# A change to a kernel

A Trainium2 kernel in raw Bass. Each change is traced through the code before it is run; then its result is given, and at the end why.

## The inputs

From the reference program:

~~~python
D_MODEL = 1024
BATCH = 1
SEQ = 512
DEPTH = 1
DEC_BATCH = 1
DEC_SEQ = 64
PAST_LEN = 512
CHUNK = 64
SSM_WIDTH = D_MODEL
SSM_GROUP = 16
SSM_GROUPS = SSM_WIDTH // SSM_GROUP
SSM_STATE = 64
N_HEADS = 16
HEAD_DIM = 64
N_KV_HEADS = 4
Q_PER_KV = N_HEADS // N_KV_HEADS
ATT_WIDTH = N_HEADS * HEAD_DIM
KV_WIDTH = N_KV_HEADS * HEAD_DIM
WINDOW = 128
WIN_CHUNKS = WINDOW // CHUNK
N_MEM = 256
X_HEADS = 4
X_HEAD_DIM = D_MODEL // X_HEADS
X_WIDTH = X_HEADS * X_HEAD_DIM
D_FF = 4 * D_MODEL
EPS = 1e-6
NEG_INF = -1e30
OFF_Q = SSM_WIDTH
OFF_K = OFF_Q + ATT_WIDTH
OFF_V = OFF_K + KV_WIDTH
OFF_GS = OFF_V + KV_WIDTH
OFF_GA = OFF_GS + D_MODEL
IN_WIDTH = OFF_GA + D_MODEL
kernel_name = "hybrid_s5_swa_streaming_step"
~~~

The reference program's inputs, by name, type and shape:

~~~text
x_prompt: float32 [1, 512, 1024]
x_sample: float32 [1, 64, 1024]
mem_prompt: float32 [1, 256, 1024]
cache_win_k: float32 [1, 1, 128, 4, 64]
cache_win_v: float32 [1, 1, 128, 4, 64]
state_ssm_re: float32 [1, 1, 64, 64]
state_ssm_im: float32 [1, 1, 64, 64]
cache_mem_k: float32 [1, 1, 256, 4, 256]
cache_mem_v: float32 [1, 1, 256, 4, 256]
norm_mix_pre: float32 [1, 1024]
norm_mix_post: float32 [1, 1024]
w_in: float32 [1, 1024, 4608]
ssm_a_re: float32 [1, 64, 64]
ssm_a_im: float32 [1, 64, 64]
ssm_log_dt: float32 [1, 64]
ssm_b_re: float32 [1, 64, 64, 16]
ssm_b_im: float32 [1, 64, 64, 16]
ssm_c_re: float32 [1, 64, 16, 64]
ssm_c_im: float32 [1, 64, 16, 64]
ssm_d: float32 [1, 1024]
w_glu: float32 [1, 1024, 1024]
attn_sinks: float32 [1, 16]
p_ssm: float32 [1, 1024, 1024]
p_att: float32 [1, 1024, 1024]
w_out: float32 [1, 1024, 1024]
norm_x_pre: float32 [1, 1024]
norm_x_post: float32 [1, 1024]
norm_mem: float32 [1, 1024]
w_xq: float32 [1, 1024, 1024]
w_xk: float32 [1, 1024, 1024]
w_xv: float32 [1, 1024, 1024]
w_xo: float32 [1, 1024, 1024]
norm_ff_pre: float32 [1, 1024]
norm_ff_post: float32 [1, 1024]
w_ff1: float32 [1, 1024, 4096]
w_ff2: float32 [1, 4096, 1024]
~~~

## The kernel

This version passes the check below. Parts that the changes do not touch are left out, as marked.

~~~python
import math
from contextlib import ExitStack
import concourse.bass as bass
from concourse import mybir
F32 = mybir.dt.float32
F32R = mybir.dt.float32r
I32 = mybir.dt.int32
ACT = mybir.ActivationFunctionType
ALU = mybir.AluOpType
AX = mybir.AxisListType
P = 128
D = 1024
KT = D // P
TP, TS = 512, 64
TT = TP + TS
# ... lines 16 to 22 left out
SB = 4
NB = TT // SB
NBP = TP // SB
PB = 4
# ... lines 27 to 40 left out
class Chain:
    def __init__(self, eng, sem):
        self.eng, self.sem, self.base, self.k, self.i, self.per = eng, sem, 0, 0, None, 0
# ... lines 44 to 47 left out
    def enter(self, i, first, per):
        self.base += self.k - first * per
        self.k, self.i, self.per, self.first = 0, i, per, first
# ... lines 51 to 54 left out
def build(nc, a):
    ds = bass.ds
    ctx = ExitStack()
    with ctx:
        def at(off, name, shape, dt=F32):
            with ExitStack() as s:
                if off:
                    s.enter_context(nc.sbuf_tensor(f"below_{name}", [P, off // 4], F32))
                return s.enter_context(nc.sbuf_tensor(name, shape, dt))
# ... lines 64 to 68 left out
        S0 = Z0 + 20 * TT * 4
# ... lines 70 to 75 left out
        cidx = at(1376, "cidx", [P, NB])
        cmask = at(1952, "cmask", [P, NB])
# ... lines 78 to 94 left out
        wraw = [at(W0 + s * 4096, f"wraw{s}", [P, KT, P]) for s in range(2)] + [at(S0 + 32768, "wraw2", [P, KT, P])] + \
# ... lines 96 to 108 left out
        st5 = at(Q0 + 24576, "st5", [PAIRS, 5, P])
        vecs = at(Q0 + 27136, "vecs", [64, P])
        off = [S0]
        def nxt(name, shape, dt=F32):
            n = 4
            for s in shape[1:]:
                n *= s
            r = at(off[0], name, shape, dt)
            off[0] += (n + 31) // 32 * 32
            return r
        btab = nxt("btab", [P, 2, 16, PAIRS])
        ctab = nxt("ctab", [P, 2, PAIRS, 16])
        pw = nxt("pw", [P, 2, 5, PAIRS])
        xm = nxt("xm", [P, 2, SB, PB, 32])
        zm = [nxt("zm0", [P, 2, PB, SB + 1, 32])]
        gmix = at(S0 + 4096, "gmix", [P, D])
        dz = at(off[0], "dz", [P, 32, PAIRS])
        xt = nxt("xt", [P, 2, SB, P])
        toep = [nxt("toep0", [P, P])]
        rho = [nxt("rho0", [P, PB, NB])]
        prod = nxt("prod", [P, 2, PB, SB + 1, 16])
        braw = at(off[0], "braw", [PAIRS, 2, P, 16])
        rot = nxt("rot", [P, 4, PB, NB])
        hs = nxt("hs", [P, 2, PB, NB + 1])
        er, ei = ([nxt(f"{n}0", [P, PB, NB])] for n in ("er", "ei"))
        turns = nxt("turns", [P, PB, NB])
        assert off[0] <= S0 + 52700, off[0] - S0
        off[0] = X0
        zm.append(nxt("zm1", [P, 2, PB, SB + 1, 32]))
        zm.append(nxt("zm2", [P, 2, PB, SB + 1, 32]))
        toep.append(nxt("toep1", [P, P]))
        for n, l in (("rho", rho), ("er", er), ("ei", ei)):
            l.append(nxt(f"{n}1", [P, PB, NB]))
        assert off[0] <= A0
        fb = at(N0 + 4 * TT * 4, "fb", [P, 2, SB, PAIRS])
        npwi = at(N0 + 4 * TT * 4 + 1024, "npwi", [P, 5, PAIRS])
        thl = at(N0 + 4 * TT * 4 + 1664, "thl", [P, 3, PAIRS])
# ... lines 146 to 152 stand in the diff
        disti = at(N0 + 2 * TT * 4, "disti", [P, 192], I32)
        slope = at(4416, "slope", [P, 8])
        off[0] = S0
        cv = nxt("cv", [P, KV])
        ck = nxt("ck", [P, KV])
        ks = nxt("ks", [P, 2, 192])
        inv = nxt("inv", [P, 4, P])
        kout = nxt("kout", [P, 2, KV])
        fout = nxt("fout", [PAIRS, 4, P])
        pta = [nxt(f"pta{b}", [P, 8, P]) for b in range(2)]
        ptb = [nxt(f"ptb{b}", [P, 4, P]) for b in range(2)]
        rdenx = nxt("rdenx", [P, 8, HD])
        cidi = at(S0, "cidi", [P, NB], I32)
        m1 = at(Q0, "m1", [P, KT, TT])
        eH = at(X0, "eH", [P, KT, 4 * CH], F32R)
        bH = at(S0, "bH", [P, KT, TT], F32R)
        bL = at(S0 + KT * TT * 4, "bL", [P, KT, TT], F32R)
        gate = at(S0 + 36864, "gate", [P, 2, TT])
        gsig = at(S0 + 36864 + 2 * TT * 4, "gsig", [P, 2, TT])
        mmH = at(K0, "mmH", [P, KT, NMEM], F32R)
        mmL = at(S0 + 36864, "mmL", [P, KT, NMEM], F32R)
        memr = [at(X0 + i * 4096, f"memr{i}", [P, D]) for i in range(2)]
        memn = [at(X0 + 8192 + i * 4096, f"memn{i}", [P, D]) for i in range(2)]
        uH = at(S0, "uH", [P, KT, TT + TS], F32R)
        uL = at(S0 + KT * (TT + TS) * 4, "uL", [P, KT, TP], F32R)
        mk = at(S0, "mk", [P, 2, D])
        mv = at(S0 + 8192, "mv", [P, 2, D])
        mkT = at(S0 + 16384, "mkT", [P, KT, NMEM])
        smk = at(S0 + 24576, "smk", [P, 2, D])
        smkT = at(K0, "smkT", [P, KT, NMEM])
        smv = at(N0, "smv", [P, 2, D])
        xq = at(Z0, "xq", [P, KT, TT])
        mvH = at(S0 + 24576, "mvH", [P, 2, D], F32R)
        mvL = at(S0 + 8192, "mvL", [P, 2, D], F32R)
        pch = at(S0 + 40960, "pch", [P, 4, NMEM])
        pt_at = ((X0, X0 + 4096), (X0 + 8192, X0 + 12288), (S0 + 32768, S0 + 36864))
        ptH = [at(o[0], f"ptH{i}", [P, 2, TP], F32R) for i, o in enumerate(pt_at)]
        ptL = [at(o[1], f"ptL{i}", [P, 2, TP], F32R) for i, o in enumerate(pt_at)]
        pcs = at(S0, "pcs", [P, 2, NMEM])
        ptcs = at(S0 + 4096, "ptcs", [P, 2, 2, P])
        oT = at(Z0, "oT", [P, 4, D])
        xT = at(Q0, "xT", [P, 4, D])
        oh_w = at(X0 + 12288, "oh_w", [P, 2, 512])
        oh = at(S0 + 40960, "oh", [P, 2, 512])
        xh = at(S0 + 46080, "xh", [P, D])
        fH = at(A0, "fH", [P, KT, TT + TS], F32R)
        fL = at(A0 + KT * (TT + TS) * 4, "fL", [P, KT, TP], F32R)
        g1 = at(N0, "g1", [P, D])
        g2 = at(N0 + 4096, "g2", [P, D])
        g3 = at(X0, "g3", [P, D])
        g4 = at(X0 + 4096, "g4", [P, D])
        gff = at(S0 + 36864, "gff", [P, D])
        comb = at(Q0 + 8192, "comb", [P, 4, 4 * P])
        s_at = (X0, X0 + 9216, Z0 + 34816)
        sumH = [at(o, f"sumH{i}", [P, 4, HT], F32R) for i, o in enumerate(s_at)]
        sumL = [at(o + 4608, f"sumL{i}", [P, 4, HT], F32R) for i, o in enumerate(s_at)]
        stmp = at(Z0 + 34816 + 4608, "stmp", [P, 4, HT])
        p_1 = at(N0 + 9216, "p_1", [P, HT])
        p_16 = at(N0 + 10368, "p_16", [P, HT])
        p_165 = at(S0 + 50176, "p_165", [P, HT])
        ndump = [at(X0 + 8192, "ndump0", [P, D]), at(X0 + 12288, "ndump1", [P, D])]
        half_s = [[at(X0 + 16384, "h00", [P, 512]), at(S0 + 50176, "h01", [P, 512])],
                  [at(N0, "h10", [P, 512]), at(N0 + 2048, "h11", [P, 512])]]
        dump = at(S0, "dump", [P, 10, 512])
        s1 = at(N0, "s1", [P, 4, 512])
# ... lines 218 to 223 stand in the diff
        def early_slabs(half):
            return q4[:, :, 0:4, half * CH:half * CH + CH]
        def early(tile, half):
            return tile[:, :, 0:4 * CH].rearrange("p (r h) (n q) -> p h r n q", h=2, q=CH)[:, half]
        def late(tile, k):
            return tile[:, k, 4 * CH:].rearrange("p (n q) -> p n q", q=CH)
        Y0, T0 = 2 * NB, 3 * NB
        v_slot = [sp_[:, :, c * NB:(c + 1) * NB] for c in range(2)]
        y_slot = sp_[:, :, Y0:Y0 + NB]
        def by_time(ap):
            return ap.rearrange("p (s c) -> p c s", s=SB)
        def sem(name):
            return ctx.enter_context(nc.semaphore(name))
        x_loaded = [sem(f"x_loaded{i}") for i in range(5)]
        v_read = sem("v_read")
        vecs_loaded = sem("vecs_loaded")
        gmix_loaded = sem("gmix_loaded")
        st5_loaded = sem("st5_loaded")
        c_loaded = sem("c_loaded")
        b_loaded = sem("b_loaded")
        w_loaded = [sem(f"w_loaded{s}") for s in range(5)]
        gate_stored = [sem(f"gate_stored{s}") for s in range(2)]
        gate_loaded = [sem(f"gate_loaded{s}") for s in range(2)]
        cache_loaded = sem("cache_loaded")
        sink_loaded = sem("sink_loaded")
        mem_loaded = [sem(f"mem_loaded{s}") for s in range(2)]
        smk_loaded = sem("smk_loaded")
        smv_loaded = sem("smv_loaded")
        stored = sem("stored")
        state_stored = sem("state_stored")
        mem_stored = sem("mem_stored")
        wh_done = sem("wh_done")
        wl_done = sem("wl_done")
        gemm_done = sem("gemm_done")
        evac_act = sem("evac_act")
        evac_dve = sem("evac_dve")
        in_h = sem("in_h")
        in_l = sem("in_l")
        raw_ready = sem("raw_ready")
        const_ready = sem("const_ready")
        ones_ready = sem("ones_ready")
        dt_ready = sem("dt_ready")
        xr_ready = sem("xr_ready")
        xnt_ready = sem("xnt_ready")
        xnt_ps = sem("xnt_ps")
        xh_done = sem("xh_done")
        xl_done = sem("xl_done")
        g_ps = sem("g_ps")
        g_cp = sem("g_cp")
        st_ps = sem("st_ps")
        st_cp = sem("st_cp")
        disc_v = sem("disc_v")
        disc_a = sem("disc_a")
        coef_ready = sem("coef_ready")
        tab_ready = sem("tab_ready")
        x_tab = sem("x_tab")
# ... lines 280 to 285 stand in the diff
        trig_ready = sem("trig_ready")
        e_ready = sem("e_ready")
        v_ps = sem("v_ps")
        h_ready = sem("h_ready")
        y_ps = sem("y_ps")
        y_evac = sem("y_evac")
        gelu_done = sem("gelu_done")
        fin_ps = sem("fin_ps")
        fin_cp = sem("fin_cp")
        va_ps = sem("va_ps")
        va_cp = sem("va_cp")
        bias_ready = sem("bias_ready")
        dist_ready = sem("dist_ready")
        kx_ready = sem("kx_ready")
        s_ps = sem("s_ps")
        s_read = sem("s_read")
        m_ready = sem("m_ready")
        p_ready = sem("p_ready")
        es_ready = sem("es_ready")
        pt_ps = sem("pt_ps")
        pta_cp = sem("pta_cp")
        ptb_cp = sem("ptb_cp")
        o_ps = sem("o_ps")
        rden_ready = sem("rden_ready")
        rdenx_ready = sem("rdenx_ready")
        sc_cleared = sem("sc_cleared")
        inv_ps = sem("inv_ps")
        inv_cp = sem("inv_cp")
        att_done = sem("att_done")
        eh_ready = sem("eh_ready")
        el_ready = sem("el_ready")
        gsig_ready = sem("gsig_ready")
        mn_ready = sem("mn_ready")
        mm_ps = sem("mm_ps")
        mmh_done = sem("mmh_done")
        mml_done = sem("mml_done")
        memr_used = sem("memr_used")
        kvt_ps = sem("kvt_ps")
# ... lines 324 to 466 left out
        def _(sp):
# ... lines 468 to 591 left out
                    sp.dma_start(x2_away[:], xT[:]).then_inc(x2_stored, 16)
                for j in range(8):
                    c, i = j // 4, j % 4
                    t = T_FF + 8 + 16 * q + j
                    if q and j < 2:
                        sp.wait_ge(wl_done, operand_at(q, 2, "RB1"))
                        sp.wait_ge(comb_ready, comb_at(q, 2, "T4"))
                    else:
                        sp.wait_ge(wl_done, slot_free(t))
                    if q == QUARTERS - 1 and j == 4:
                        sp.wait_ge(wl_done, operand_at(q, 3, "T4"))
                        sp.dma_start(xT[:], x2_away[:]).then_inc(x2_back, 16)
                    sp.dma_start(wraw[j % 2][:].rearrange("p (k a) c -> p k (a c)", k=2),
                                 w_ff2[:, 8 * q + 2 * i:8 * q + 2 * i + 2, 512 * c:512 * c + 512]).then_inc(w_loaded[j % 2], 16)
            for u in range(4):
                if u == 1:
                    sp.wait_ge(yh_ready, 1)
                    sp.dma_start(a["y_sample"][0], oh[0:TS].rearrange("p c x -> p (c x)")).then_inc(stored, 16)
                for n, c in enumerate((slice(0, D),) if u < 3 else (slice(0, D // 2), slice(D // 2, D))):
                    sp.wait_ge(y_ready, u + 1 + n)
                    sp.dma_start(a["y_prompt"][0][u * P:(u + 1) * P, c], oT[:, u, c]).then_inc(stored, 16)
            sp.wait_ge(stored, 16 * 8)
            sp.wait_ge(state_stored, 16 * 8)
            sp.wait_ge(mem_stored, 16 * 2)
        @block.gpsimd
        def _(pool):
            seq = Chain(pool, pool_seq)
            g = nc.gpsimd
            g.iota(cidi[:, 0:NBP], pattern=[[1, NBP]], base=0, channel_multiplier=0)
            seq(g.iota(cidi[:, NBP:NB], pattern=[[1, NB - NBP]], base=0, channel_multiplier=0))
            seq(g.tensor_copy(cidx[:], cidi[:]))
            seq(g.tensor_scalar(cmask[:], cidx[:], 1.0, 0.0, ALU.min, ALU.add))
            seq(g.memset(ident[:], 0.0))
            g.affine_select(out=ident[:], in_=ident[:], compare_op=ALU.not_equal, fill=1.0, base=0,
                            pattern=[[-1, P]], channel_multiplier=1).then_inc(const_ready, 1)
            for j in range(2):
                r = slice(64 * j, 64 * j + 64)
                seq(g.iota(disti[r, :], pattern=[[-1, 192]], base=2 * CH, channel_multiplier=1))
# ... lines 630 to 635 stand in the diff
                return ap.unsqueeze(len(ap.shape)).broadcast_to(shape)
            def phase_args(m):
                sh = [P, PB, NB]
                th = bk(thl[:, 0, ds(PB * m, PB)], sh)
                tl = bk(thl[:, 1, ds(PB * m, PB)], sh)
                ci = cidx[:].unsqueeze(1).broadcast_to(sh)
                e0 = earg[:, 0].rearrange("p (j c) -> p j c", j=PB)
                e1 = earg[:, 1].rearrange("p (j c) -> p j c", j=PB)
                g.tensor_tensor(e1, ci, tl, ALU.mult)
                seq(g.tensor_tensor(e0, ci, th, ALU.mult))
                pool.wait_ge(turns_ready, m + 1)
                seq(g.tensor_tensor(e0, e0, turns[:], ALU.subtract))
                g.tensor_tensor(e0, e0, e1, ALU.add).then_inc(earg_ready, 1)
            def in_table(m):
                pool.wait_ge(tab_ps, m)
                sh = [P, PB, SB, 16]
                for c, (f0, f1, op) in enumerate(((0, 1, ALU.subtract), (1, 0, ALU.add))):
                    for i, (f, b) in enumerate(((f0, 0), (f1, 1))):
                        fa = fb[:, f, :, ds(PB * m, PB)].rearrange("p s j -> p j s").unsqueeze(3).broadcast_to(sh)
                        ba = btab[:, b, :, ds(PB * m, PB)].rearrange("p k j -> p j k").unsqueeze(2).broadcast_to(sh)
                        last = g.tensor_tensor(prod[:, i, :, 0:SB, :], fa, ba, ALU.mult)
                    seq(last)
                    for h in range(2):
                        r = slice(64 * h, 64 * h + 64)
                        seq(g.tensor_tensor(xm[r, c, :, :, 16 * h:16 * h + 16].rearrange("p s j k -> p j s k"), prod[r, 0, :, 0:SB, :],
                                            prod[r, 1, :, 0:SB, :], op))
            def out_table(m):
                if m >= 3:
                    pool.wait_ge(y_ps, m - 2)
                zb = zm[m % 3]
                sh = [P, PB, SB + 1, 16]
                sets = (((pw[:, 0], 0), (pw[:, 1], 1), ALU.subtract), ((npwi[:], 0), (pw[:, 0], 1), ALU.subtract))
                for c, (f0, f1, op) in enumerate(sets):
                    for i, (f, b) in enumerate((f0, f1)):
                        fa = f[:, :, ds(PB * m, PB)].rearrange("p s j -> p j s").unsqueeze(3).broadcast_to(sh)
                        ca = ctab[:, b, ds(PB * m, PB), :].unsqueeze(2).broadcast_to(sh)
                        last = g.tensor_tensor(prod[:, i], fa, ca, ALU.mult)
                    seq(last)
                    for h in range(2):
                        r = slice(64 * h, 64 * h + 64)
# ... lines 676 to 680 left out
            def e_table(m):
# ... lines 682 to 684 left out
                e0 = earg[:, 0].rearrange("p (j c) -> p j c", j=PB)
                e1 = earg[:, 1].rearrange("p (j c) -> p j c", j=PB)
# ... lines 687 to 693 left out
            for m in range(PAIRS // PB):
# ... lines 695 to 702 left out
            pool.wait_ge(evac_act, 20)
            pool.wait_ge(h_ready, 7)
            for half in range(2):
                there = slice(64 - 64 * half, 128 - 64 * half)
# ... lines 707 to 713 left out
            for half in range(2):
                there = slice(64 - 64 * half, 128 - 64 * half)
                g.tensor_copy(ksx[64 * half:64 * half + 64], ks[there]).then_inc(kx_ready, 1)
# ... lines 717 to 765 left out
        def _(act):
# ... lines 767 to 821 left out
            def evac_z(t, j):
                act.wait_ge(gemm_done, t + 1)
                if 8 <= t < 16:
# ... lines 825 to 827 left out
                    last.then_inc(evac_act, 1)
                elif t < 2:
                    u = z[:, t, :].rearrange("p (s c) -> p c s", s=SB)
                    s_.activation(u[:, 0:64], gp[:, t, 0:256].rearrange("p (c s) -> p c s", s=SB), ACT.Copy)
                    s_.activation(u[:, 64:NB], gp[:, 2 + t, 0:320].rearrange("p (c s) -> p c s", s=SB), ACT.Copy) \
                      .then_inc(evac_act, 1)
                elif t < 8:
                    s_.activation(z[:, t, :].rearrange("p (s h c) -> p h c s", s=SB, h=2),
                                  result(j).rearrange("p h (c s) -> p h c s", s=SB), ACT.Copy).then_inc(evac_act, 1)
                else:
                    s_.activation(halves(z[:, t, :]), result(j), ACT.Copy).then_inc(evac_act, 1)
            def whole_turns(m):
                act.wait_ge(earg_ready, m) if m else act.wait_ge(thl_ready, 1)
                for j in range(PB):
                    last = s_.activation(turns[:, j, :], cidx[:], ACT.Identity, bias=magic[:, 0:1],
                                         scale=thl[:, 0, PB * m + j:PB * m + j + 1])
                seq(last)
                s_.activation(turns[:], turns[:], ACT.Identity, bias=magic[:, 1:2]).then_inc(turns_ready, 1)
            def trig(m):
                act.wait_ge(earg_ready, m + 1)
                if m >= 2:
                    act.wait_ge(h_ready, m - 1)
                for j in range(PB):
                    s_.activation(rho[m % 2][:, j, :], cmask[:], ACT.Copy, scale=thl[:, 2, PB * m + j:PB * m + j + 1])
                seq(s_.activation(earg[:, 1], earg[:, 0], ACT.Abs))
                s_.activation(er[m % 2][:].rearrange("p j c -> p (j c)"), earg[:, 1], ACT.Sin, scale=-TWO_PI, bias=halfpi[:, 0:1])
                s_.activation(earg[:, 1], earg[:, 1], ACT.Sin, scale=-math.pi, bias=halfpi[:, 0:1])
                s_.activation(earg[:, 0], earg[:, 0], ACT.Sin, scale=math.pi).then_inc(trig_ready, 1)
            for t in range(8):
                split_h(t + AHEAD, t + AHEAD)
                if t == 0:
                    evac_z(0, 0)
                    evac_z(1, 1)
                    act.wait_ge(st_ps, 1)
                    s_.activation(dz[:, 0:5, :], sp_[:, 3, 0:160].rearrange("p (i r) -> p i r", i=5), ACT.Copy).then_inc(st_cp, 1)
                    act.wait_ge(g_ps, 1)
                    s_.activation(gains[:], sp_[:, 2, 0:64], ACT.Copy).then_inc(g_cp, 1)
                if t == 1:
                    act.wait_ge(st_ps, 2)
                    for c in range(2):
                        for q in range(2):
                            src = sp_[0:64, 2 * c + q, :].rearrange("p (r g k) -> p g r k", g=2, k=16)
                            for h in range(2):
                                last = s_.activation(ctab[64 * h:64 * h + 64, c, 16 * q:16 * q + 16, :], src[:, h], ACT.Copy)
                    last.then_inc(st_cp, 1)
                    act.wait_ge(st_cp, 2)
                    s_.activation(dz[:, 5], dz[:, 2], ACT.Exp).then_inc(disc_a, 1)
                if t == 2:
                    act.wait_ge(st_ps, 3)
                    s_.activation(btab[:].rearrange("p c k r -> p c (k r)"), sp_[:, 0:2, :], ACT.Copy).then_inc(st_cp, 1)
                    act.wait_ge(disc_v, 1)
                    s_.activation(dz[:, 10], dz[:, 6], ACT.Exp)
                    s_.activation(thl[:, 2], dz[:, 6], ACT.Exp, scale=4.0)
                    s_.activation(dz[:, 11], dz[:, 8], ACT.Sin, scale=0.5)
# ... lines 882 to 898 stand in the diff
                    act.wait_ge(gate_stored[j % 2], 8 * (n - j % 2))
                s_.activation(halves(sq[:, j % 2]), result(j), ACT.Copy).then_inc(evac_act, 1)
                act.wait_ge(evac_act, t + 1)
                act.dma_start(gates[ds(n, 1)].rearrange("o p c -> p (o c)"), sq[:, j % 2]).then_inc(gate_stored[j % 2], 16)
            def z_out(t):
                if t < 20:
                    evac_z(t, t)
                else:
                    evac_gate(t, t, t - 20)
            def ssm_step(m):
                for i, t in enumerate(SSM_SLABS[m]):
                    split_h(t + AHEAD, t + AHEAD)
                    z_out(t)
                    if i == 0 and m < 6:
                        whole_turns(m + 2)
                    if i == 1 and m < 7:
                        xt_copy(m + 1)
                if m < 6:
                    trig(m + 2)
            for t in range(8, 12):
                split_h(t + AHEAD, t + AHEAD)
                z_out(t)
                if t == 9:
                    xt_copy(0)
            trig(1)
            for m in range(7):
                ssm_step(m)
            def values(i):
                s_.activation(vp[:, 2 * i:2 * i + 2, :], sp_[:, 2 * (i % 2):2 * (i % 2) + 2, 0:KV], ACT.Copy)
            def by_half(ap):
                return ap.rearrange("p (h c) -> p h c", h=2)
# ... lines 930 to 935 stand in the diff
            act.wait_ge(h_ready, 8)
            values(0)
            values(1)
            s_.activation(by_half(kout[:, 0, :]), sp_[:, 0:2, KV:KV + P], ACT.Copy)
            s_.activation(ks[:, :, 0:128], sp_[:, 2:4, KV:KV + P], ACT.Copy).then_inc(va_cp, 1)
            z_out(b35)
            s_.activation(ks[:, :, 128:192], z[:, 16:18, TP:TT], ACT.Copy).then_inc(va_cp, 1)
            act.wait_ge(va_ps, 2)
            values(2)
            values(3)
            s_.activation(by_half(vp[:, 8, :]), sp_[:, 0:2, KV:KV + P], ACT.Copy)
            s_.activation(by_half(kout[0:TS, 1, :]), sp_[0:TS, 2:4, KV:KV + P], ACT.Copy)
            s_.activation(fout[:], sp_[0:PAIRS, :, KV + P:512], ACT.Copy).then_inc(va_cp, 1)
            split_h(c35 + AHEAD, c35 + AHEAD)
            z_out(c35)
            def soften(n, b, c0, half):
                if half == 0:
                    act.wait_ge(m_ready, n + 1)
                for i in range(4 * half, 4 * half + 4):
                    row = sc[b][:, i, :] if c0 < 128 else sc[b][:, i, 0:64] if i % 2 else sc[b][:, i, 128:192]
                    last = s_.activation(row, row, ACT.Exp, bias=negm[:, b, i:i + 1],
                                         accum_out=den[:, b, i:i + 1])
                if half:
                    last.then_inc(p_ready, 1)
                    s_.activation(esink[:, b, :], esink[:, b, :], ACT.Exp).then_inc(es_ready, 1)
            def band_step(n, b, wide=True, c0=0):
                for h in range(2):
                    if wide:
                        act.wait_ge(pt_ps, 2 * n + h + 1)
                        s_.activation(pta[b][:, 4 * h:4 * h + 4, :],
                                      sp_[:, 0, :].rearrange("p (i c) -> p i c", i=4), ACT.Copy).then_inc(pta_cp, 1)
                    if c0 is not None:
                        soften(n + 1, 1 - b, c0, h)
                act.wait_ge(inv_ps, n + 1)
                if not isinstance(n, int) or n:
                    act.wait_ge(att_done, n)
                s_.activation(inv[:].rearrange("p r c -> p (r c)"), sp_[:, 3, :], ACT.Copy).then_inc(inv_cp, 1)
# ... lines 973 to 979 left out
            def early_h(half):
                act.wait_ge(att_done, 4)
                act.wait_ge(y_ps, 8)
# ... lines 983 to 998 left out
            for j in range(8):
# ... lines 1000 to 1007 left out
                s_.activation(bH[:, j, :].rearrange("p (c s) -> p c s", s=SB), by_time(z[:, j, :]), ACT.Copy).then_inc(in_h, 1)
                if j:
                    gate_sig(j)
            for j in range(8):
                split_h(T_GLU + j + AHEAD, j + AHEAD)
                act.wait_ge(gemm_done, T_GLU + j + 1)
                s_.activation(halves(raw[:, j % 2]), result(j), ACT.Sigmoid).then_inc(evac_act, 1)
# ... lines 1015 to 1080 left out
            def evac_mem(n):
                act.wait_ge(gemm_done, T_XK + 4 * n + 4)
                dst = mk if n < 2 else mv
                for m in range(2):
                    s_.activation(dst[:, m, 512 * (n % 2):512 * (n % 2) + 512], KV_BANK[n][m], ACT.Copy).then_inc(evac_act, 1)
# ... lines 1086 to 1102 left out
            act.wait_ge(evac_act, ACT_BEFORE[T_XQ])
# ... lines 1104 to 1289 left out
        def _(dve):
# ... lines 1291 to 1325 left out
            def row_l(i):
                t0, n = tok[i]
                dve.wait_ge(xh_done, i + 1) if i < 4 else dve.wait_ge(in_h, KT)
                c = slice(t0, t0 + n)
# ... lines 1330 to 1353 left out
            for t in range(8):
# ... lines 1355 to 1396 left out
                if t == 4:
# ... lines 1398 to 1406 left out
                    for s in range(SB):
                        n = SB - 1 - s
# ... lines 1409 to 1423 left out
            def b4(ap, m):
                return ap[:, ds(PB * m, PB)].unsqueeze(2)
# ... lines 1426 to 1442 left out
            def scan_and_turn(m):
# ... lines 1444 to 1453 left out
                v.tensor_tensor(hs[:, 0, :, 1:NB + 1], rot[:, 0], rot[:, 2], ALU.subtract)
                v.scalar_tensor_tensor(rot[:, 1], rot[:, 1], 2.0, ei[b][:], ALU.mult, ALU.mult)
                seq(v.tensor_tensor(rot[:, 3], rot[:, 3], er[b][:], ALU.mult))
                seq(v.tensor_tensor(hs[:, 1, :, 1:NB + 1], rot[:, 1], rot[:, 3], ALU.add))
                v.tensor_copy(fin[:, :, PB * m:PB * m + PB, 0:1], hs[:, :, :, NBP:NBP + 1])
                seq(v.tensor_copy(fin[:, :, PB * m:PB * m + PB, 1:2], hs[:, :, :, NB:NB + 1]))
                v.tensor_copy(hs[:, :, :, NBP:NBP + 1], init[:, :, PB * m:PB * m + PB].unsqueeze(3)).then_inc(h_ready, 1)
            def y_out(m):
                dve.wait_ge(y_ps, m + 1)
                u = z[:, m, :].rearrange("p (s c) -> p s c", s=SB)
# ... lines 1464 to 1544 left out
            for j in range(8):
# ... lines 1546 to 1548 left out
                if j:
                    cut_l(bL[:, j, :].rearrange(natural, s=SB), by_time(z[:, j, :]), bH[:, j, :].rearrange(natural, s=SB))
# ... lines 1551 to 1555 left out
                if j == 0:
                    cut_l(bL[:, j, :].rearrange(natural, s=SB), by_time(z[:, j, :]), bH[:, j, :].rearrange(natural, s=SB))
            for j in range(8):
                split_l(T_GLU + j + AHEAD, j + AHEAD)
                dve.wait_ge(evac_act, ACT_BEFORE[T_GLU] + j + 1)
                dve.wait_ge(in_l, n_in[0])
                v.tensor_tensor(sq[:, j % 2].rearrange(natural, s=SB), raw[:, j % 2].rearrange(natural, s=SB), by_time(z[:, j, :]),
# ... lines 1563 to 1580 left out
            def mem_cut(i):
                dve.wait_ge(mmh_done, i + 1)
                for k in range(KT):
                    c = slice(i * P, (i + 1) * P)
# ... lines 1585 to 1766 left out
            def finish_unit(u, roots):
# ... lines 1768 to 1772 left out
                else:
# ... lines 1774 to 1776 left out
                    for c in ((slice(0, D),) if u < 3 else (slice(0, D // 2), slice(D // 2, D))):
# ... lines 1778 to 1901 left out
        def _(pe):
            mm = nc.tensor.matmul
            tr = nc.tensor.transpose
            def gemm(t, j, xh, xl, free, ready=None, cols=((0, HT), (HT, HT)), middle=None):
# ... lines 1906 to 1909 left out
                for k in range(KT):
# ... lines 1911 to 1914 left out
                    for w, y in ((wH[s], xh), (wH[s], xl), (wL[s], xh)):
                        for h, (c0, n) in enumerate(cols):
                            last = mm(gp[:, b + h, 0:n], w[:, k, :], y[:, k, c0:c0 + n],
# ... lines 1918 to 1920 left out
            def first_slabs(h):
                for t in range(2):
                    c0, n = ((0, 256), (256, 320))[h]
                    if h == 0 and t == 0:
                        for done, w, y in (((wh_done, 1), wH[0], aH), ((xl_done, 2), wH[0], aL), ((wl_done, 1), wL[0], aH)):
# ... lines 1926 to 1929 left out
                            for k in range(KT):
                                mm(gp[:, 0, 0:n], w[:, k, :], y[:, k, c0:c0 + n],
# ... lines 1932 to 1935 left out
                    for k in range(KT):
                        if h == 0 and k == 4:
                            turn_rows(3 + t)
                        for w, y in ((wH[t], aH), (wH[t], aL), (wL[t], aH)):
                            last = mm(gp[:, 2 * h + t, 0:n], w[:, k, :], y[:, k, c0:c0 + n],
# ... lines 1941 to 1952 left out
            def keep_busy(count):
                for i in range(count):
                    mm(gp[:, 1, 0:P], ones[:], ones[:], start=True, stop=True)
# ... lines 1956 to 1965 left out
            def z_slab(t, j, ready=None, middle=None):
                free = (evac_act, 2 if t == 2 else t - 1)
# ... lines 1968 to 1994 left out
            def table(m):
                pe.wait_ge(tab_ready, m + 1)
                if m == 0:
                    pe.wait_ge(st_cp, 3)
                else:
                    pe.wait_ge(v_read, m)
                    pe.wait_ge(toep_cp, m)
                    pe.wait_ge(y_evac, m)
                for c in range(2):
                    for q in range(SB):
                        i = SB * c + q
                        tr(sp_[:, i // 2, (i % 2) * P:(i % 2 + 1) * P], xm[:, c, q].rearrange("p j k -> p (j k)"), ident[:])
                for h in range(2):
                    for c in range(2):
                        for j in range(PB):
                            last = mm(sp_[32 * j:32 * j + 32, h, T0:T0 + 64], xm[:, c, SB - 1, j, :],
                                      zm[m % 3][:, c, j, 2 * h:2 * h + 2, :].rearrange("p s k -> p (s k)"),
                                      start=(c == 0), stop=(c == 1), tile_position=(0, 32 * j))
                last.then_inc(tab_ps, 1)
            def inputs(m):
                pe.wait_ge(xtab_cp, m + 1)
                pe.wait_ge(toep_cp, m + 1)
                pe.wait_ge(evac_act, 8)
                for c in range(2):
                    for q in range(SB):
                        for j in range(PB):
                            r = slice(32 * j, 32 * j + 32)
                            last = mm(sp_[:, j, c * NB:(c + 1) * NB], xt[r, c, q, :], z[r, m, q * NB:(q + 1) * NB],
                                      start=(q == 0), stop=(q == SB - 1), tile_position=(32 * j, 0))
                last.then_inc(v_ps, 1)
            def y(q, j):
                return sp_[32 * j:32 * j + 32, q, Y0:Y0 + NB]
            def from_states(m, first):
                for q in range(SB):
                    for c in range(2):
                        for j in range(PB):
                            last = mm(y(q, j), zm[m % 3][:, c, j, q + 1, :], hs[:, c, j, 0:NB], start=(c == 0 and first),
# ... lines 2032 to 2043 stand in the diff
                pe.wait_ge(v_read, m + 2)
                pe.wait_ge(y_evac, m + 1)
                from_states(m, True)
                from_inputs(m, False).then_inc(y_ps, 1)
            z_slab(8, 0)
            z_slab(9, 1)
            table(0)
            z_slab(10, 2)
            z_slab(11, 3)
            inputs(0)
            def band_scores(n, b, c0, keys):
                pe.wait_ge(kx_ready, 4 if n == 8 else 2)
                for kv in range(4):
                    if n >= 1 and kv in (0, 2):
                        pe.wait_ge(s_read, 2 * n - 1 + kv // 2)
                    for par in range(2):
                        r = slice(64 * par, 64 * par + 64)
                        i = 4 * par + kv
                        last = mm(gp[:, i // 2, (i % 2) * 192 + c0:(i % 2) * 192 + 192],
                                  q4[r, kv, n], keys(kv, par)[r], start=True, stop=True)
                last.then_inc(s_ps, 1)
            def first_scores():
                pe.wait_ge(kx_ready, 2)
                keys = k_keys(0, 128)
                for par in range(2):
                    pe.wait_ge(evac_act, T_PATT - 1 + par)
                    for kv in range(4):
                        r = slice(64 * par, 64 * par + 64)
                        i = 4 * par + kv
                        last = mm(gp[:, i // 2, (i % 2) * 192 + 128:(i % 2) * 192 + 192], q4[r, kv, 0], keys(kv, par)[r],
                                  start=True, stop=True)
                last.then_inc(s_ps, 1)
            def k_keys(n, c0):
                c = slice(CH * n - 2 * CH + c0, CH * n + CH)
                return lambda kv, par: (z[:, 16 + kv // 2, c] if kv % 2 == par else kx[:, kv // 2, c])
            def sample_keys(kv, par):
                return (ks if kv % 2 == par else ksx)[:, kv // 2, :]
# ... lines 2081 to 2100 left out
            def last_turns():
# ... lines 2102 to 2112 left out
                for h in range(2):
                    last = mm(sp_[TS:P, h, KV:KV + P], z[:, 18 + h, 0:CH], ident[:], start=True, stop=True, tile_position=(0, 64))
# ... lines 2115 to 2125 left out
            from_states(7, False).then_inc(y_ps, 1)
# ... lines 2127 to 2133 left out
            def keep_turning(count):
                for i in range(count):
                    mm(sp_[:, 3, 0:P], ones[:], ones[:], start=True, stop=True)
            def patt_half(j, h, part=slice(0, 2)):
# ... lines 2138 to 2142 left out
                for done, group in ((eh_ready if h == 0 else in_h, ((wH[j % 4], xh), (wL[j % 4], xh))),
# ... lines 2144 to 2146 left out
                    for k in range(KT):
                        if j == 0 and h == 1:
                            pe.wait_ge(done, IN_ATT + k + 1)
                        for w, y in group:
                            last = mm(dst, w[:, k, :], y[:, k, :], start=(k == 0 and w is wH[j % 4] and y is xh),
# ... lines 2152 to 2154 left out
            def band_step(n, b, wide, v_wide, v_narrow, scores, meanwhile=None):
# ... lines 2156 to 2179 left out
                for piece in (("wide",) if wide else ()) + ("narrow",):
# ... lines 2181 to 2184 left out
                    for kv in range(4):
                        c = slice(kv * HD, (kv + 1) * HD)
                        for par in range(2):
# ... lines 2188 to 2190 left out
                            if piece == "wide":
                                last = mm(dst, v_wide(c), pta[b][:, 2 * kv + par, :], tile_position=(0, 64 * par), **st)
                            else:
                                r = slice(64 * par, 64 * par + 64)
                                last = mm(dst, v_narrow(c, par), ptb[b][r, kv, :], tile_position=(64 * par, 64 * par), **st)
# ... lines 2196 to 2207 left out
            band_step(7, 1, True, v_pair(5), v_one(7), lambda: patt_half(0, 0, slice(0, 1)), lambda: patt_half(0, 0, slice(1, 2)))
            band_step(8, 0, True, lambda c: cv[:, c], v_one(8), lambda: patt_half(1, 0, slice(0, 1)), lambda: patt_half(1, 0, slice(1, 2)))
# ... lines 2210 to 2217 left out
            for j in range(8):
                free = (evac_dve, 8 + j - 1) if j < 2 else (evac_act, ACT_BEFORE[T_GLU] + j - 1)
                gemm(T_GLU + j, j, bH, bL, free, IN_Y if j == 0 else None)
            for j in range(8):
                free = (evac_act, ACT_BEFORE[T_PSSM] + j - 1) if j < 2 else (evac_dve, 8 + j - 1)
# ... lines 2223 to 2230 left out
            def by_token(dst, s, k, kk, u, yH=fH, yL=fL):
                if u == "h":
                    passes = [(yH[:, k, TP:TT + TS], w) for w in (wH[s], wL[s])]
                else:
                    c0 = slice(u * P, (u + 1) * P)
                    passes = [(yH[:, k, c0], wH[s]), (yH[:, k, c0], wL[s]), (yL[:, k, c0], wH[s])]
                for m, (y, w) in enumerate(passes):
                    wk = w[:].rearrange("p k c -> p (k c)")[:, 512 * kk:512 * kk + 512]
                    last = mm(dst, y, wk, start=(k == 0 and m == 0), stop=(k == KT - 1 and m == len(passes) - 1))
# ... lines 2240 to 2283 left out
            def key_turn(i):
                if i % 2 == 0:
                    pe.wait_ge(evac_act, ACT_BEFORE[T_XK] + i + 2)
# ... lines 2287 to 2295 left out
            for j in range(16):
                n, i = j // 4, j % 4
                pe.wait_ge(wl_done, T_XK + j + 1)
                if i == 0 and n >= 2:
                    pe.wait_ge(evac_act, ACT_BEFORE[T_XK] + 2 * (n - 1))
                for kk in range(2):
                    for m in range(2):
# ... lines 2303 to 2307 left out
                        k, c = 2 * i + kk, slice(m * P, (m + 1) * P)
                        for y, w in ((mmH, wH[i]), (mmH, wL[i]), (mmL, wH[i])):
                            last = mm(KV_BANK[n][m], y[:, k, c], w[:].rearrange("p k c -> p (k c)")[:, 512 * kk:512 * kk + 512],
# ... lines 2311 to 2327 left out
            def head_scores(h):
# ... lines 2329 to 2331 left out
                for i in range(4):
                    for d in range(2):
                        last = mm(sp_[:, i // 2, (i % 2) * NMEM:(i % 2 + 1) * NMEM], xq[:, 2 * h + d, i * P:(i + 1) * P],
                                  mkT[:, 2 * h + d, :], start=(d == 0), stop=(d == 1))
                last.then_inc(xs_ps, 1)
            def sample_scores():
                pe.wait_ge(smk_cp, 4)
                for i in range(2):
                    for d in range(2):
                        for par in range(2):
                            k = 2 * (2 * i + par) + d
                            last = mm(gp[64 * par:64 * par + 64, 2, i * NMEM:(i + 1) * NMEM], xq[:, k, TP:TT], smkT[:, k, :],
                                      start=(d == 0), stop=(d == 1), tile_position=(0, 64 * par), skip_group_check=True)
# ... lines 2345 to 2363 left out
            def head_mix(h):
# ... lines 2365 to 2370 left out
                for kk in range(2):
                    c = slice((2 * h + kk) * P, (2 * h + kk + 1) * P)
                    for m in range(2):
                        for w, y in ((mvH, ptH), (mvL, ptH), (mvH, ptL)):
                            last = mm(MIX_BANK[h][:, kk, :], w[:, m, c], y[h % 3][:, m, :], start=(m == 0 and w is mvH and y is ptH),
                                      stop=(m == 1 and y is ptL))
                last.then_inc(xo_ps, 1)
            def sample_mix():
# ... lines 2379 to 2381 left out
                for k in range(KT):
                    i, par = k // 4, k // 2 % 2
                    for m in range(2):
                        last = mm(gp[:, 2, k * TS:(k + 1) * TS], smv[:, m, k * P:(k + 1) * P], ptcs[:, i, m, par * TS:(par + 1) * TS],
# ... lines 2386 to 2388 left out
            for j in range(8):
                free = (evac_act, ACT_BEFORE[T_XQ] + 2 * (j - 1)) if j < 2 else (evac_dve, DVE_BEFORE[T_XQ] + j - 1)
# ... lines 2391 to 2438 left out
            def first_ff1(j, h, ks=range(KT)):
# ... lines 2440 to 2444 left out
                for n_done, (k, w, y) in enumerate(products):
                    if j == 0 and n_done == 2 * KT:
                        pe.wait_ge(bl_done, (7, 10)[h])
                    last = mm(d, w[:, k, :], y[:, k, c0:c0 + n], start=(n_done == 0 and ks[0] == 0),
# ... lines 2449 to 2471 left out
            def parts(q, j, ks):
                t = T_FF + 16 * q + j
                s, d = j % 4, PAIR[FF1_PAIR[q][j]]
                for k in ks:
                    for w, y in ((wH[s], bH), (wH[s], bL), (wL[s], bH)):
                        for h in range(2):
                            last = mm(d[:, h, 0:HT], w[:, k, :], y[:, k, h * HT:(h + 1) * HT],
# ... lines 2479 to 2493 left out
            def pair_products(q, p):
                lower = slice(0, HT)
                upper = slice(HT, TT)
# ... lines 2497 to 2500 left out
                for name in PRODUCTS:
# ... lines 2502 to 2518 left out
                    for k in range(4):
                        for w, y in ((wH[i], yH), (wH[i], yL), (wL[i], yH)):
                            last = mm(bank[name], w[:, k0 + k, :], y[:, kk + k, c],
# ... lines 2522 to 2582 left out
def kernel(**inputs):
# ... lines 2584 to 2588 left out
    for name in _INS:
        arr = np.ascontiguousarray(inputs[name])
        arrays[f"in_{name}"] = arr
        aps[name] = nc.dram_tensor(f"in_{name}", arr.shape, mybir.dt.from_np(arr.dtype), kind="ExternalInput").ap()
    for name, shape in _OUTS:
        aps[name] = nc.dram_tensor(f"out_{name}", shape, F32, kind="ExternalOutput").ap()
# ... lines 2595 to 2597 left out
~~~

## The check

Each version is built for the chip and then run in the instruction-level simulator with its race detector on. The run must end, and the outputs must be finite and agree with the reference within bounds. A version can fail by a data race, a semaphore race, a deadlock, NaN or inf, wrong values, a read of memory that it has not written, or a refusal by the build. The simulator fills memory that was never written with NaN and refuses most reads of bytes that still belong to an earlier tile.

## Change 1, to the kernel above

~~~diff
--- before.py
+++ after.py
@@ -146,7 +146,10 @@
         earg = raw
         sc = [at(A0 + b * 6144, f"sc{b}", [P, 8, 192]) for b in range(2)]
         kx = at(S0 + 42016, "kx", [P, 2, TT])
-        ksx = at(S0 + 48928, "ksx", [P, 2, 192])
+        ksx = at(S0 + 46624, "ksx", [P, 2, 192])
+        t2 = at(S0 + 48928, "t2", [P, PB, P])
+        u2 = [at(S0 + 50976 + j * NB * 4, f"u2_{j}", [P, NB]) for j in range(3)] + [at(4480, "u2_3", [P, NB])]
+        u2x = at(S0 + 50976, "u2x", [P, 3, NB])
         vp = at(S0 + 26624, "vp", [P, 9, KV])
         bias = at(X0 + 10752, "bias", [P, 8, 192])
         dist = at(S0 + 52704, "dist", [P, 192])
@@ -218,6 +221,8 @@
         gp = ctx.enter_context(nc.psum_tensor("gp", [P, 4, 512], F32))
         sp_ = ctx.enter_context(nc.psum_tensor("sp", [P, 4, 512], F32))
         gates = nc.dram_tensor("gates_scratch", (16, P, TT), F32).ap()
+        u_away = nc.dram_tensor("u_scratch", (8, P, TT), F32).ap()
+        t_away = nc.dram_tensor("t_scratch", (8, P, P), F32).ap()
         x2_away = nc.dram_tensor("x2_scratch", (P, 4, D), F32).ap()
         def late_slab(k):
             return q4[:, k // 2, 4:9, (k % 2) * CH:(k % 2 + 1) * CH]
@@ -280,6 +285,8 @@
         tab_ps = sem("tab_ps")
         xtab_cp = sem("xtab_cp")
         toep_cp = sem("toep_cp")
+        away_stored = sem("away_stored")
+        turned_loaded = sem("turned_loaded")
         earg_ready = sem("earg_ready")
         turns_ready = sem("turns_ready")
         thl_ready = sem("thl_ready")
@@ -630,6 +637,7 @@
             g.tensor_copy(dist[:], disti[:]).then_inc(dist_ready, 1)
             pool.wait_ge(dist_ready, 1)
             g.memset(xm[:], 0.0)
+            g.memset(t2[:], 0.0)
             g.memset(zm[0][:], 0.0)
             seq(g.memset(fin[:], 0.0))
             def bk(ap, shape):
@@ -882,17 +890,35 @@
                     s_.activation(dz[:, 12], dz[:, 9], ACT.Sin, scale=-0.5, bias=halfpi[:, 0:1]).then_inc(disc_a, 1)
                 if t >= 2:
                     evac_z(t, t)
+                    act.wait_ge(evac_act, t + 1)
+                    act.dma_start(u_away[t], z[:, t, :]).then_inc(away_stored, 16)
+                if t in (2, 3):
+                    act.dma_start(u_away[t - 2], z[:, t - 2, :]).then_inc(away_stored, 16)
                 if t == 4:
                     whole_turns(0)
                 if t == 5:
                     trig(0)
             whole_turns(1)
+            def turned_loads(m):
+                if m:
+                    act.wait_ge(y_ps, m)
+                act.wait_ge(away_stored, 16 * (8 + m + 1))
+                for s in range(SB):
+                    r = slice(32 * s, 32 * s + 32)
+                    u = u_away[m, :, s * NB:(s + 1) * NB].rearrange("(j r) c -> r j c", r=32)
+                    act.dma_start(u2x[r], u[:, 0:3]).then_inc(turned_loaded, 16)
+                    act.dma_start(u2[3][r], u[:, 3]).then_inc(turned_loaded, 16)
+                    act.dma_start(t2[r, :, 32 * s:P], t_away[m, :, 0:P - 32 * s].rearrange("(j r) k -> r j k", r=32)).then_inc(turned_loaded, 16)
             def xt_copy(m):
+                if m:
+                    turned_loads(m - 1)
                 act.wait_ge(tab_ps, m + 1)
                 s_.activation(xt[:].rearrange("p c (a s) q -> p (c a) (s q)", a=2), sp_[:, :, 0:2 * P], ACT.Copy).then_inc(xtab_cp, 1)
                 if m >= 2:
-                    act.wait_ge(y_ps, m - 1)
+                    act.wait_ge(away_stored, 16 * (8 + m))
                 s_.activation(toep[m % 2][:].rearrange("p (b c) -> p b c", b=2), sp_[:, 0:2, T0:T0 + 64], ACT.Copy).then_inc(toep_cp, 1)
+                act.wait_ge(toep_cp, m + 1)
+                act.dma_start(t_away[m], toep[m % 2][:]).then_inc(away_stored, 16)
             def evac_gate(t, j, n):
                 act.wait_ge(gemm_done, t + 1)
                 if not isinstance(n, int) or n >= 2:
@@ -930,6 +956,7 @@
             a35, b35, c35 = SSM_SLABS[7]
             split_h(a35 + AHEAD, a35 + AHEAD)
             z_out(a35)
+            turned_loads(7)
             split_h(b35 + AHEAD, b35 + AHEAD)
             act.wait_ge(va_ps, 1)
             act.wait_ge(kx_ready, 2)
@@ -2032,12 +2059,11 @@
                                       stop=(c == 1 and not first), tile_position=(0, 32 * j))
                 return last
             def from_inputs(m, first):
+                pe.wait_ge(turned_loaded, 16 * 12 * (m + 1))
                 for q in range(SB):
-                    for n in range(q + 1):
-                        for j in range(PB):
-                            r = slice(32 * j, 32 * j + 32)
-                            last = mm(y(q, j), toep[m % 2][r, 32 * n:32 * n + 32], z[r, m, (q - n) * NB:(q - n + 1) * NB],
-                                      start=(n == 0 and first), stop=(n == q and not first), tile_position=(32 * j, 32 * j))
+                    for j in range(PB):
+                        last = mm(y(q, j), t2[:, j, 32 * q:32 * q + 32], u2[j][:], start=first, stop=not first,
+                                  tile_position=(0, 32 * j))
                 return last
             def outputs(m):
                 pe.wait_ge(h_ready, m + 1)
~~~

### Trace

1. The hunks in order.
- Hunk 1 moves `ksx` from S0+48928 to S0+46624 and adds `t2` (S0+48928, [P,4,128]), `u2[0..2]` (S0+50976+576j), `u2[3]` (4480) and `u2x` (S0+50976, [P,3,144]).
- Hunk 2 adds the DRAM tensors `u_away` (8,P,576) and `t_away` (8,P,P).
- Hunk 3 adds the semaphores `away_stored` and `turned_loaded`.
- Hunk 4 adds the Pool `g.memset(t2[:], 0.0)`.
- Hunk 5, ACT: stores `z[:, t]` to `u_away`; new `turned_loads(m)` with 12 DMAs; `xt_copy` calls it, swaps the `y_ps` wait for `away_stored`, and stores `toep` to `t_away[m]`.
- Hunk 6 calls `turned_loads(7)` after `z_out(a35)`.
- Hunk 7, PE: `from_inputs` waits on `turned_loaded` and runs one K=128 matmul per (q, j) from `t2` and `u2[j]`.

2. Space. NB = 576/4 = 144. `kx` is 2·576·4 = 4608 bytes and ends at S0+46624. `ksx` is 1536 bytes and ends at S0+48160. `t2` is 2048 bytes, S0+48928 to 50976. The three `u2` pieces take 1728 bytes and end at S0+52704, where `dist` starts. `u2[3]` covers 4480 to 5056; `slope` ends at 4448.
The `nxt` chain in bytes: btab 4096, ctab 4096, pw 1280, xm 4096, zm0 5120 (18688), xt 4096, toep0 512, rho0 2304 (25600), prod 2560 (28160), rot 9216 (37376), hs 4640 (42016), er 2304, ei 2304 (46624), turns 2304 (48928). The old `ksx` started just past `turns`; the new one lies on `turns`. The last `whole_turns(7)` runs in `ssm_step(5)`, and the Pool reads `turns` in `phase_args` before it writes `ksx`, behind `pool.wait_ge(h_ready, 7)`. That `h_ready` value needs er/ei of step 6, hence `trig(6)`, which follows `whole_turns(7)` on ACT. The overlap looks ordered. What sits at 4480 to 5056 is in left-out lines.

3. The `u_away` stores. For t = 2..7 the store follows `act.wait_ge(evac_act, t + 1)`; `evac_z(t)` brings `evac_act` to t+1, so the source is complete. Slabs 0 and 1 are stored at t = 2 and 3 behind waits for 3 and 4. That is 6 + 2 = 8 DMAs, and `away_stored` reaches 128. None of them is waited for in this loop.

4. Counting `away_stored` through `xt_copy`.
- `xt_copy(0)`: no `turned_loads`, stores `t_away[0]`; the total issued is 144.
- `xt_copy(1)`: `turned_loads(0)` waits for 16·9 = 144, which is everything issued. It then stores `t_away[1]`; total 160.
- `xt_copy(2)`: `turned_loads(1)` waits for 160, then the toep wait is 16·10 = 160. Stores `t_away[2]`; total 176.
- `xt_copy(4)`: `turned_loads(3)` waits for 16·12 = 192, and four t-stores plus eight u-stores give 192.
- `xt_copy(7)`: `turned_loads(6)` waits for 240, then stores `t_away[7]`; total 256. `turned_loads(7)` waits for 16·16 = 256.
Can a later store fill an earlier count? The Trainium skill, "DMA: Bandwidth & Descriptors", warns of that for a shared semaphore. Here each later store is issued by ACT after the wait that precedes it, so every wait equals the full issued sum and no partial count meets it.

5. `turned_loaded`. Each call gives 4·3 = 12 DMAs, 192 counts. PE waits for 192(m+1). `turned_loads(m+1)` is issued only after `act.wait_ge(y_ps, m+1)`, and `y_ps` reaches m+1 on the last matmul of `from_inputs(m, False)`, behind that PE wait. The same wait keeps the reload off `t2` and `u2` while PE reads them. For m = 7 the load waits for `y_ps` 7, given by `outputs(6)`. Closed by `act.wait_ge(y_ps, m)`.

6. Is there a cycle? `outputs(m)` needs `v_read` m+2, which needs `inputs(m+1)`, which needs `xtab_cp` m+2 from `xt_copy(m+1)`. That call first runs `turned_loads(m)`, waiting for `y_ps` m from `outputs(m-1)`, the same value the old code waited for inside `xt_copy(m+1)`, now earlier than the `xt` copy. `outputs(m-1)` needs only `xt_copy(m)`. A cycle arises only if PE places `inputs(m+1)` before `outputs(m-1)`; `table(m+1)` already waits for `y_evac` m+1 ahead of it, so those outputs precede it in some form. That count sits oddly with `outputs(m)` needing `v_read` m+2; the initial value of `y_evac` and the PE loop are left out. For m = 7, `from_inputs(7, True)` comes before `from_states(7, False)`, and ACT issues `turned_loads(7)` before `act.wait_ge(va_ps, 1)`. No printed line closes a cycle.

7. Values. Old: y(q,j) = Σ over n of toep[32j+r, 32n+k] · z[32j+r, (q−n)·NB+c]. New: partition 32s+r holds u = z[32j+r, s·NB+c], and `t2[32s+r, j, 32s+x]` = toep[32j+r, x]. Column 32q+k gives x = 32(q−s)+k, so n = q−s. For q < s the columns lie below 32s and hold the memset zeros. The sums match. Out partition 32j with `tile_position=(0, 32*j)` is the form `from_states` uses. For m = 7, `start=first` clears bank q per quadrant once for each (q, j), and `from_states` then accumulates.

8. The memset against the loads. `g.memset(t2)` is followed by `seq(g.memset(fin...))`, so the Pool's later `tab_ready` comes after it; `tab_ps`, `toep_cp` and `away_stored` 144 lead to `turned_loads(0)`. Ordered, with the body of `seq` left out. The region was `ksx` before; earlier users of S0+48928 are not printed.

9. The removed `y_ps` wait on `toep[m % 2]`. PE no longer reads `toep`; the only reader is the store of `t_away[m-2]`, covered by 16·(8+m).

10. The stores read `z[:, m]`, and `y_out(m)` overwrites it on DVE after `y_ps` m+1. That count follows `turned_loaded`, which follows `away_stored` ≥ 144. All eight reads are complete by then.

11. Names. `u2x` is written by the DMA, and PE reads the same bytes as `u2_0`, `u2_1`, `u2_2`: `mm(y(q, j), t2[:, j, ...], u2[j][:], ...)`. Who writes under the name `u2_0`? No line does: `act.dma_start(u2x[r], u[:, 0:3])` writes `u2x`, and only `u2[3][r]` is written under its own name. `at` makes a separate `nc.sbuf_tensor` for each name. At `from_inputs(0, False)`, q = 0, j = 0, the moving operand `u2_0` covers bytes last written as `u2x`. The check refuses most reads of bytes that belong to another tile, and this matmul's read meets that rule on every schedule.

12. Later reuse: `p_165` and `h01` at S0+50176 come long after, behind PE progress. `t2` is not overlapped by `ksx` any more.

13. Weighing. The semaphore counts close, the algebra matches and the DRAM round trips are ordered. A deadlock through the unseen PE loop and a race on `turns` or 4480 remain possible but unsupported. The certain fault is step 11: the first `from_inputs` matmul reads `u2_0`, never written under that name. The forecast is a refused read of bytes owned by `u2x`.

Verdict before the run: it reads memory that it has not written, or goes out of bounds (chance of passing: 22 in 100).

### Result

The version read memory that it had not written, or went out of bounds.

~~~text
RuntimeError: Attempt to read data for sbuf tensor u2_0 (id: 172) accessed memory that's potentially conflicting with
  - u2x (line 63, 
~~~

## Trying a fix

Step 11 found it. The refused read is of `u2_0` (id 172) and the owner named is `u2x`; line 63 lies in `at`, and the message is cut there. PE has to read pieces 0 to 2 through `u2x`; `u2_3` already matches. Patching the reader keeps the three-piece load.

~~~diff
--- before.py
+++ after.py
@@ -2063,5 +2063,5 @@
                 for q in range(SB):
                     for j in range(PB):
-                        last = mm(y(q, j), t2[:, j, 32 * q:32 * q + 32], u2[j][:], start=first, stop=not first,
+                        last = mm(y(q, j), t2[:, j, 32 * q:32 * q + 32], u2x[:, j] if j < 3 else u2[3][:], start=first, stop=not first,
                                   tile_position=(0, 32 * j))
                 return last
~~~

`u2x[:, j]` names the same 576 bytes per partition that the load filled, so the read meets its owner, and shape, counts and space stay as they were. The first refusal stopped the run at step 0, so later steps are untested: later users of 4480 to 5056, the new place of `ksx` on `turns`, and the last load beside `from_inputs(7, True)`. The printed orders of steps 4 to 7 hold, which favours a pass. Chance of passing: 66 in 100.

The patched version passed the check.

The run confirms that the name was the refusal and that no second fault shows in the simulator; the patched version was not run on a chip. The patch only quiets the check: the matmul reads the same bytes at the same time as before, and nothing of the change is given up. It leaves `u2_0` to `u2_2` declared and unused; the `u2 = [...]` line could hold slices of `u2x` instead. No run tested a single hunk alone.

## Why change 1 failed

The deciding rule comes from the check: most reads of bytes that belong to another tensor are refused, this matmul's operand among them, and `at` creates a separate `nc.sbuf_tensor` for each name, whatever the address. Before the change `from_inputs` read `toep[m % 2]` and `z` under the names that ACT had written. By the code, the read follows the loads behind `pe.wait_ge(turned_loaded, 16 * 12 * (m + 1))` at the same addresses, so only the checker objects; neither version was run on a chip.

The trace in hindsight. Step 11 decided it. One sentence of step 2 is false: `trig(6)` does not follow `whole_turns(7)` on ACT. `ssm_step(m)` calls `whole_turns(m + 2)` and ends with `trig(m + 2)`, so `trig(6)` closes `ssm_step(4)` and `whole_turns(7)` comes after it, in `ssm_step(5)`; `h_ready` 7 by way of `trig(6)` therefore does not order `ksx` after `turns`. What can order it is the Pool's own sequence: `phase_args(7)` waits for `turns_ready` 8 before it reads `turns`, provided that the left-out Pool loop runs it ahead of the `ksx` copies.

Step 2 left the contents of 4480 to 5056 to left-out lines, step 6 rested on the unseen PE loop and `y_evac`, and step 8 on the unseen body of `seq`. The patched version keeps `ksx` on `turns`, the tile at 4480, and every wait on `away_stored`, `turned_loaded` and `y_ps`, so the deadlock and race doubts of step 13 are settled for the simulator, not for the chip.

To carry over. When a change places two tensors on overlapping SBUF bytes with `at`, at the same offset or not, check that each reader uses the tensor under which the bytes it wants were last written; a slice of the written tensor keeps the two the same.
